# A change to a kernel

A Trainium2 kernel in Tile. Each change is traced through the code before it is run; then its result is given, and at the end why.

## The reference

~~~python
import math
import jax
import jax.numpy as jnp
from jax import lax
import numpy as np
D_MODEL = 1024
BATCH = 1
SEQ = 1024
DEPTH = 1
DEC_BATCH = 1
DEC_SEQ = 256
PAST_LEN = 128
D_CONV = D_MODEL
CONV_WIDTH = 3
D_MLSTM = D_MODEL
N_MLSTM_HEADS = 4
HEAD_DIM = D_MLSTM // N_MLSTM_HEADS
CHUNK = 128
N_GATE_SLOTS = 4
D_IN = 4 * D_CONV + 5 * D_MLSTM + N_GATE_SLOTS * N_MLSTM_HEADS + 2 * D_MODEL
EPS = 1e-6
NEG_BIG = -1e30
kernel_name = "hybrid_conv_mlstm_bidir_encoder"
def rms_norm(x, g):
    xf = x.astype(jnp.float32)
    y = xf * lax.rsqrt(jnp.mean(xf * xf, axis=-1, keepdims=True) + EPS)
    return (y * g.astype(jnp.float32)).astype(x.dtype)
def split_combined(p):
    sizes = [D_CONV, D_CONV, D_CONV, D_CONV,
             D_MLSTM, D_MLSTM, D_MLSTM, D_MLSTM, D_MLSTM,
             N_GATE_SLOTS * N_MLSTM_HEADS,
             2 * D_MODEL]
    idx = []
    acc = 0
    for s in sizes[:-1]:
        acc += s
        idx.append(acc)
    return jnp.split(p, idx, axis=-1)
def centred_dwconv3(u, w, b):
    up = jnp.pad(u, ((0, 0), (1, 1), (0, 0)))
    return up[:, :-2] * w[0] + up[:, 1:-1] * w[1] + up[:, 2:] * w[2] + b
def mlstm_chunkwise(q, k, v, i_pre, f_pre):
    bsz, seq, nh, d = q.shape
    nc = seq // CHUNK
    def chunks4(a):
        return a.reshape(bsz, nc, CHUNK, nh, d).transpose(1, 0, 3, 2, 4)
    def chunks3(a):
        return a.reshape(bsz, nc, CHUNK, nh).transpose(1, 0, 3, 2)
    logf = jax.nn.log_sigmoid(f_pre)
    mask = jnp.tril(jnp.ones((CHUNK, CHUNK), dtype=bool))
    def body(carry, inp):
        C, n, m = carry
        qc, kc, vc, ic, lfc = inp
        b = jnp.cumsum(lfc, axis=-1)
        Dlog = b[..., :, None] - b[..., None, :] + ic[..., None, :]
        Dlog = jnp.where(mask, Dlog, NEG_BIG)
        inter = b + m[..., None]
        m_t = jnp.maximum(jnp.max(Dlog, axis=-1), inter)
        Dexp = jnp.exp(Dlog - m_t[..., None])
        inter_w = jnp.exp(inter - m_t)
        S = jnp.einsum('bhtd,bhsd->bhts', qc, kc) * Dexp
        num = jnp.einsum('bhts,bhsd->bhtd', S, vc) + inter_w[..., None] * jnp.einsum('bhtd,bhde->bhte', qc, C)
        den_raw = jnp.sum(S, axis=-1) + inter_w * jnp.einsum('bhtd,bhd->bht', qc, n)
        den = jnp.maximum(jnp.abs(den_raw), jnp.exp(-m_t))
        h = num / den[..., None]
        bL = b[..., -1]
        a = bL[..., None] - b + ic
        m_new = jnp.maximum(bL + m, jnp.max(a, axis=-1))
        w = jnp.exp(a - m_new[..., None])
        decay = jnp.exp(bL + m - m_new)
        C_new = decay[..., None, None] * C + jnp.einsum('bhs,bhsd,bhse->bhde', w, kc, vc)
        n_new = decay[..., None] * n + jnp.einsum('bhs,bhsd->bhd', w, kc)
        return (C_new, n_new, m_new), h
    init = (jnp.zeros((bsz, nh, d, d), jnp.float32),
            jnp.zeros((bsz, nh, d), jnp.float32),
            jnp.zeros((bsz, nh), jnp.float32))
    _, hs = lax.scan(body, init, (chunks4(q), chunks4(k), chunks4(v), chunks3(i_pre), chunks3(logf)))
    return hs.transpose(1, 0, 3, 2, 4).reshape(bsz, seq, nh, d)
def mixer_layer(x, c, w_ada, b_ada, norm_g, w_in, b_gates, conv_w, conv_b, mh_norm_g,
                w_proj_conv, w_proj_mlstm, w_out):
    bsz, seq, _ = x.shape
    mod = c @ w_ada + b_ada
    shift, scale, gate = jnp.split(mod[:, None, :], 3, axis=-1)
    h = rms_norm(x, norm_g) * (1.0 + scale) + shift
    p = h @ w_in
    cb, cc, cx, cz, q, k, v, o, mz, gpre, gmerge = split_combined(p)
    y_conv = cb * centred_dwconv3(cc * cx, conv_w, conv_b) * jax.nn.silu(cz)
    qf = q.astype(jnp.float32).reshape(bsz, seq, N_MLSTM_HEADS, HEAD_DIM)
    kf = k.astype(jnp.float32).reshape(bsz, seq, N_MLSTM_HEADS, HEAD_DIM) * (HEAD_DIM ** -0.5)
    vf = v.astype(jnp.float32).reshape(bsz, seq, N_MLSTM_HEADS, HEAD_DIM)
    g = gpre.astype(jnp.float32).reshape(bsz, seq, N_GATE_SLOTS, N_MLSTM_HEADS) + b_gates.astype(jnp.float32)
    h_fwd = mlstm_chunkwise(qf, kf, vf, g[:, :, 0], g[:, :, 1])
    h_bwd = jnp.flip(mlstm_chunkwise(jnp.flip(qf, 1), jnp.flip(kf, 1), jnp.flip(vf, 1),
                                     jnp.flip(g[:, :, 2], 1), jnp.flip(g[:, :, 3], 1)), 1)
    hm = h_fwd + h_bwd
    hm = hm * lax.rsqrt(jnp.mean(hm * hm, axis=-1, keepdims=True) + EPS)
    hm = hm * mh_norm_g.astype(jnp.float32).reshape(N_MLSTM_HEADS, HEAD_DIM)
    hm = hm.reshape(bsz, seq, D_MLSTM).astype(x.dtype)
    y_m = jax.nn.sigmoid(o) * hm * jax.nn.silu(mz)
    g_conv, g_mlstm = jnp.split(jax.nn.sigmoid(gmerge), 2, axis=-1)
    merged = g_conv * (y_conv @ w_proj_conv) + g_mlstm * (y_m @ w_proj_mlstm)
    return x + gate * (merged @ w_out)
def setup_inputs(seed: int = 0) -> dict:
    key = jax.random.key(seed)
    ks = jax.random.split(key, 20)
    f32 = jnp.float32
    D = D_MODEL
    nrm = lambda k, shape, s: jax.random.normal(k, shape, f32) * s
    forget_base = 3.0 + jnp.linspace(0.0, 3.0, N_MLSTM_HEADS, dtype=f32)
    b_gates = jnp.stack([
        nrm(ks[0], (DEPTH, N_MLSTM_HEADS), 0.1),
        forget_base + nrm(ks[1], (DEPTH, N_MLSTM_HEADS), 0.1),
        nrm(ks[2], (DEPTH, N_MLSTM_HEADS), 0.1),
        forget_base + nrm(ks[3], (DEPTH, N_MLSTM_HEADS), 0.1),
    ], axis=1)
    return {
        "x_prompt": nrm(ks[4], (BATCH, SEQ, D), 1.0),
        "x_sample": nrm(ks[5], (DEC_BATCH, DEC_SEQ, D), 1.0),
        "c_prompt": nrm(ks[6], (BATCH, D), 1.0),
        "c_sample": nrm(ks[7], (DEC_BATCH, D), 1.0),
        "w_ada": nrm(ks[8], (DEPTH, D, 3 * D), 0.1 * D ** -0.5),
        "b_ada": nrm(ks[9], (DEPTH, 3 * D), 0.02),
        "norm_g": 1.0 + nrm(ks[10], (DEPTH, D), 0.02),
        "w_in": nrm(ks[11], (DEPTH, D, D_IN), D ** -0.5),
        "b_gates": b_gates,
        "conv_w": nrm(ks[12], (DEPTH, CONV_WIDTH, D_CONV), CONV_WIDTH ** -0.5),
        "conv_b": nrm(ks[13], (DEPTH, D_CONV), 0.02),
        "mh_norm_g": 1.0 + nrm(ks[14], (DEPTH, D_MLSTM), 0.02),
        "w_proj_conv": nrm(ks[15], (DEPTH, D_CONV, D), D_CONV ** -0.5),
        "w_proj_mlstm": nrm(ks[16], (DEPTH, D_MLSTM, D), D_MLSTM ** -0.5),
        "w_out": nrm(ks[17], (DEPTH, D, D), D ** -0.5),
        "final_norm_g": 1.0 + nrm(ks[18], (D,), 0.02),
    }
def reference(x_prompt, x_sample, c_prompt, c_sample, w_ada, b_ada, norm_g, w_in, b_gates,
              conv_w, conv_b, mh_norm_g, w_proj_conv, w_proj_mlstm, w_out, final_norm_g):
    def trunk(x, c):
        for l in range(DEPTH):
            x = mixer_layer(x, c, w_ada[l], b_ada[l], norm_g[l], w_in[l], b_gates[l], conv_w[l],
                            conv_b[l], mh_norm_g[l], w_proj_conv[l], w_proj_mlstm[l], w_out[l])
        return rms_norm(x, final_norm_g)
    y_prompt = trunk(x_prompt, c_prompt)
    y_sample = trunk(x_sample, c_sample)
    return (y_prompt, y_sample)
_drawn_inputs = setup_inputs
def setup_inputs(seed=0):
    import zlib
    import numpy as np
    out = dict(_drawn_inputs(seed))
    spreads = {}
    factors = {'b_ada': 6.929,
     'norm_g': 8.0,
     'b_gates': 4.101,
     'conv_b': 172.109,
     'mh_norm_g': 200.0,
     'w_proj_mlstm': 3.117,
     'final_norm_g': 22.149}
    for name, (base, spread) in spreads.items():
        noise = np.random.default_rng([zlib.crc32(name.encode()), seed]).standard_normal(out[name].shape)
        drawn = base * np.exp(spread * noise) if base else spread * noise
        out[name] = jnp.asarray(drawn.astype(out[name].dtype))
    for name, factor in factors.items():
        out[name] = (out[name] * factor).astype(out[name].dtype)
    return out
~~~

## The kernel

This version passes the check below. Parts that the changes do not touch are left out, as marked.

~~~python
from contextlib import ExitStack
from itertools import chain
import concourse.bass as bass
import concourse.tile as tile
from concourse import mybir
from concourse.masks import make_identity
from concourse._compat import with_exitstack
F32 = mybir.dt.float32
F32R = mybir.dt.float32r
AF = mybir.ActivationFunctionType
ALU = mybir.AluOpType
DRAM = bass.MemoryType.DRAM
PSUM = bass.MemoryType.PSUM
P = 128
D = 1024
KT = D // P
# ... lines 17 to 20 left out
NC = T // P
EPS = 1e-6
# ... lines 23 to 31 left out
def fp(ap):
    return ap.bitcast(F32)
class Board:
# ... lines 35 to 37 left out
        def __init__(self, pool, shape, dt, tag, bufs, t=None):
# ... lines 39 to 49 left out
        self.writer, self.readers, self.places = {}, {}, {}
    def buf(self, pool, shape, dt, tag, bufs, t=None):
        b = self.Buf(pool, shape, dt, tag, bufs, t)
        self.places.setdefault((id(pool), tag), []).append(b)
        return b
    def op(self, eng, us, f, r=(), w=(), after=(), low=False, slack=0.0):
        o = self.Op()
        o.eng, o.us, o.f, o.low, o.step, o.n, o.played, o.slack = eng, us, f, low, self.step, len(self.ops), False, slack
        o.before = set(after)
        for t in r:
            if t in self.writer:
                o.before.add(self.writer[t])
        for t in w:
            o.before.update(self.readers.get(t, ()))
            if t in self.writer:
                o.before.add(self.writer[t])
        for t in w:
            self.writer[t], self.readers[t] = o, []
        for t in r:
            if t not in w:
                self.readers.setdefault(t, []).append(o)
        o.before.discard(o)
        o.bufs = list(dict.fromkeys(b for t in (*r, *w) for b in (t if isinstance(t, tuple) else (t,)) if isinstance(b, self.Buf)))
        for b in o.bufs:
            b.users.append(o)
        self.ops.append(o)
        return o
    def order(self):
        free = dict.fromkeys(("PE", "DVE", "ACT", "POOL", "SP"), 0.0)
        lanes = free["SP"] = self.FIRST
        after, count = {}, {}
# ... lines 81 to 85 left out
        spare, turn, left = {}, {}, {}
# ... lines 87 to 93 left out
        at, res = {}, []
# ... lines 95 to 161 left out
):
    nc = tc.nc
    V, A, G, PE = nc.vector, nc.scalar, nc.gpsimd, nc.tensor
    dma = nc.sync.dma_start
# ... lines 166 to 173 left out
    wo = w_out[0].rearrange("(k p) n -> p k n", p=P)
    const = ctx.enter_context(tc.tile_pool(name="const", bufs=1))
    dram = ctx.enter_context(tc.tile_pool(name="dram", bufs=1, space=DRAM))
    pstack = ctx.enter_context(ExitStack())
    psA = pstack.enter_context(tc.tile_pool(name="psA", bufs=2, space=PSUM))
    a_dr = dram.tile([P, P], F32, name="a_dr")
    zc_dr = dram.tile([D, T], F32, name="zc_dr")
    gb_dr = dram.tile([2, D], F32, name="gb_dr")
    yc_dr = [dram.tile([D, T], F32, name="yc_dr" + part) for part in "HL"]
    kn_dr = dram.tile([T, D], F32, name="kn_dr")
    ex_dr = dram.tile([NH * NC // 2, P, 4 * P], F32, name="ex_dr")
    ym_dr = dram.tile([D, T], F32, name="ym_dr")
    og_dr = dram.tile([D, T], F32, name="og_dr")
    th_dr = dram.tile([2 * D, T], F32, name="th_dr")
    qT_dr = dram.tile([D, T], F32, name="qT_dr")
# ... lines 189 to 195 stand in the diff
    G.memset(masks[:], 0.0)
    G.affine_select(out=masks[:, 0, :], in_=masks[:, 0, :], pattern=[[-1, P]], compare_op=ALU.is_ge,
                    fill=NEG, base=0, channel_multiplier=1)
    G.affine_select(out=masks[:, 1, :], in_=masks[:, 1, :], pattern=[[1, P]], compare_op=ALU.is_ge,
                    fill=NEG, base=0, channel_multiplier=-1)
# ... lines 201 to 205 left out
    A.dma_start(rows[0:8, :], c_prompt.rearrange("a (r p) -> (a r) p", p=P))
    A.dma_start(rows[8:16, :], c_sample.rearrange("a (r p) -> (a r) p", p=P))
# ... lines 208 to 218 left out
    def load_pair(pool, src, ca, cb, bufs):
        raws = []
        for j in range(2):
            raw = pool.tile([P, 4, 2 * P], F32, tag="raw", bufs=bufs, name="raw")
# ... lines 223 to 229 left out
    def split_w(pool, src, eng, shape=(P, 4, P)):
        wh = pool.tile(list(shape), F32R, tag="wh", name="wh")
        wl = pool.tile(list(shape), F32R, tag="wl", name="wl")
# ... lines 233 to 235 left out
    s1 = const.tile([P, KT, 2], F32, name="s1")
    shf = const.tile([P, KT, 2], F32, name="shf")
    board = Board()
    op, buf = board.op, board.buf
    hand = ctx.enter_context(ExitStack())
    hand.enter_context(tc.manual_schedule(engines={e.engine for e in (V, A, G, PE, nc.sync)}))
    wp = ctx.enter_context(tc.tile_pool(name="wp", bufs=4))
# ... lines 243 to 255 left out
    def load(kb, dst, src, r, w, low=False):
        op("SP", kb, lambda: dma(dst(), src), r=r, w=w, low=low)
    def store(kb, dst, src, r, w=()):
# ... lines 259 to 261 left out
    def split_op(src, r, shape=(P, 4, P)):
        wh, wl = (buf(wp, list(shape), F32R, nm, 4) for nm in ("wh", "wl"))
        op("ACT", .63, lambda: A.copy(wh[:], src()), r=r, w=[wh])
        op("POOL", 1.4, lambda: G.tensor_tensor(out=wl[:], in0=src(), in1=fp(wh[:]), op=ALU.subtract), r=[*r, wh], w=[wl])
# ... lines 266 to 295 left out
    rst, ssq = (const.tile([P, NC], F32, name=nm) for nm in ("rst", "ssq"))
    GROUPS = [range(0, 3), range(3, 5), range(5, 8), range(8, 10)]
    def both_parts(nm, src, ks=range(4)):
# ... lines 299 to 303 left out
            op("DVE", .83, lambda hi=hi, lo=lo, x=x: V.tensor_tensor(out=lo(), in0=x[:], in1=fp(hi()), op=ALU.subtract),
               r=[(x, 0), (x, 1), bh], w=[bl])
    def combine(out, a, b, o=ALU.subtract):
        for i in range(4):
            op("DVE", .83, lambda i=i: V.tensor_tensor(out=out[i][:], in0=a[i][:], in1=b[i][:], op=o),
               r=[(a[i], 0), (a[i], 1), (b[i], 0), (b[i], 1)], w=[(out[i], 0), (out[i], 1)])
# ... lines 310 to 328 left out
                    op("DVE", 1.3, lambda c=c, x=x, out=out: V.tensor_tensor_reduce(
                        out=out(), in0=x(), in1=x(), op0=ALU.mult,
                        op1=ALU.add, scale=1.0, scalar=0.0, accum_out=ssq[:, c:c + 1]), r=[tok], w=[jt, ("ssq", c)])
# ... lines 332 to 335 left out
            op("DVE", .2, lambda: V.tensor_scalar(out=ssq[:, s], in0=ssq[:, s], scalar1=1.0 / D, scalar2=EPS, op0=ALU.mult,
                                                  op1=ALU.add), r=sq, w=sq)
# ... lines 338 to 348 left out
                op("DVE", .75, lambda c=c, x=x: V.tensor_scalar(out=x(), in0=x(), scalar1=rst[:, c:c + 1], scalar2=None,
                                                                op0=ALU.mult), r=[tok, ("rst", cs[0])], w=[tok])
# ... lines 351 to 365 left out
                    op("DVE", .39 + .1 * len(cs), lambda px=px, dst=dst, d0=d0, sc=sc, sh=sh: V.tensor_scalar(
                        out=dst[:, d0:d0 + tn], in0=px[:, :tn], scalar1=sc, scalar2=sh, op0=ALU.mult, op1=ALU.add),
                       r=[px, tok], w=[(dst, int(d0 > 0))])
# ... lines 369 to 373 left out
        op("DVE", .15, lambda: V.tensor_copy(cz4()[:, :, 0:2], cv_), r=[ctok], w=[ctok])
# ... lines 375 to 398 left out
        half = (lambda i: ident[:, 64 * i:64 * i + 64].rearrange("p (j r) -> p j r", r=32)[:, :, 0:2])
        op("DVE", .15, lambda: V.tensor_tensor(out=sel[:], in0=half(0), in1=half(1), op=ALU.add), w=["sel"])
# ... lines 401 to 423 left out
            op("DVE", .65, lambda: V.tensor_copy(m[:].rearrange("p a b -> p (a b)"), t[:, hf, :]), r=[(t, hf)], w=[m])
# ... lines 425 to 429 left out
        def fetch(*items):
            for it in items:
                board.step = -20
                if it[0] == "x":
                    for c in GROUPS[it[1]]:
                        load_x(c)
                    board.step = -14 if it[1] < 2 else -5
                    norm_x(GROUPS[it[1]])
                elif it[0] == "r":
                    later_rows(True)
                elif it[0] == "w":
                    load_wa(it[1])
                    board.step = -18 + it[1] // 4 * 16
                    if it[1] < 7:
                        adaln(it[1])
                else:
                    early_load(*it)
        fetch(("w", 0), ("x", 0), ("w", 1), ("w", 2), ("r",), ("x", 1), ("w", 3), (0, 8))
        B11, B21, B12, B22 = (xt[jl] for jl in ((0, 0), (1, 0), (0, 1), (1, 1)))
        lows, highs = range(4), range(4, 8)
        for kt in lows:
# ... lines 451 to 460 left out
        for kt in lows:
# ... lines 462 to 466 left out
        for kt in lows:
# ... lines 468 to 500 left out
        at[0] = 12
    def qtile():
        return buf(rp, [P, TH2], F32, "q", 5)
    def big():
        return buf(rp, [P, T], F32, "big", 2)
# ... lines 506 to 510 left out
        A.activation(out, in_, AF.Tanh, bias=zero[:, 0:1], scale=0.5)
    def times_1p(out, th, x):
        V.scalar_tensor_tensor(out=out, in0=th, scalar=1.0, in1=x, op0=ALU.add, op1=ALU.mult)
# ... lines 514 to 535 left out
        def load(self):
            ca, cb = self.cols
            self.raw = [raw_tile() for _ in range(2)]
            for j, raw in enumerate(self.raw):
                if cb == ca + P:
                    load(512, lambda raw=raw: raw[:], win[:, 4 * j:4 * j + 4, ca:ca + 2 * P], (), [(raw, 0), (raw, 1)])
                else:
                    for i, c in enumerate((ca, cb)):
                        load(256, lambda raw=raw, i=i: raw[:, :, i * P:(i + 1) * P], win[:, 4 * j:4 * j + 4, c:c + P],
                             (), [(raw, i)])
# ... lines 546 to 550 left out
        def comb(self, x, y, o=ALU.subtract):
            t = buf(cp, [P, 4, P], F32, "comb", 5)
            op("DVE", .9, lambda: V.tensor_tensor(out=t[:], in0=x(), in1=y(), op=o), r=[x.tok, y.tok], w=[t])
            f = (lambda: t[:])
            f.tok = t
            return f
# ... lines 557 to 583 left out
        def plus(acc, t, dst=None):
            dst = dst or new_q()
            op("DVE", .82, lambda: V.tensor_tensor(out=two(dst()), in0=acc[:, :, 0:TQ], in1=two(t()), op=ALU.add),
               r=[acc, t.tok], w=[dst.tok])
            return dst
        def out(self, i, acc, t, spent=False):
            dst, then = self.o[i]
            if dst is not None:
                dst = dst()
            then(self.plus(acc, t, t if spent and dst is None else dst))
# ... lines 594 to 634 left out
    todo, made, at, lasts = [], {}, [0], []
    def add(st, jobs=None):
        todo.extend((st, i) for i in (range(len(st.jobs)) if jobs is None else jobs))
# ... lines 638 to 642 left out
        st, i = todo[k]
# ... lines 644 to 646 left out
        _, mv, take = st.jobs[i]
        acc = buf(psX, [P, 2, 512], F32, "acc", 3)
# ... lines 649 to 660 left out
    def advance(until):
        for k in range(at[0], until):
            go(k)
        at[0] = until
# ... lines 665 to 703 left out
            op("POOL", 1.65, lambda: G.tensor_tensor(out=dst(), in0=dst(), in1=t(), op=ALU.mult), r=[dst.tok, t.tok], w=[dst.tok])
# ... lines 705 to 738 left out
                    op("POOL", 1.6, lambda: G.tensor_tensor(out=cv().bitcast(F32R), in0=cv(), in1=H(), op=ALU.subtract),
                       r=[cv.tok, H.tok], w=[cv.tok])
# ... lines 741 to 768 left out
        places = [big() for _ in range(2)]
# ... lines 770 to 775 left out
        def parts():
            V.tensor_copy(gw()[:, :, 0:16], graw())
            V.tensor_tensor(out=gw()[:, :, 16:32], in0=graw(), in1=fp(gw()[:, :, 0:16]), op=ALU.subtract)
# ... lines 779 to 794 left out
        gb = Slice(a, lo_)
# ... lines 796 to 801 left out
            op("DVE", .82, lambda ps=ps, g=g: V.tensor_tensor(out=two(g()[0:32, :]), in0=head(ps), in1=two(gb()[0:32, :]), op=ALU.add),
               r=[ps, gb.tok], w=[g.tok])
# ... lines 804 to 816 left out
    def recurrences():
        places = [big(), big()]
# ... lines 819 to 856 left out
        then("DVE", .25)(lambda: V.scalar_tensor_tensor(out=e[:], in0=f, scalar=-1.0, in1=f, op0=ALU.mult, op1=ALU.min))
# ... lines 858 to 896 left out
        def _():
# ... lines 898 to 911 left out
        def _():
# ... lines 913 to 919 left out
        def _():
# ... lines 921 to 925 left out
        def _():
# ... lines 927 to 939 left out
        def _():
# ... lines 941 to 949 left out
        def _():
            for t, sc in ((kind(1), 1.0), (kind(2), -1.0), (kind(3), 1.0), (dv, 1.0)):
                A.activation(t, t, AF.Exp, bias=zero[:, 0:1], scale=sc)
        then("DVE", .2)(lambda: V.tensor_scalar(out=kind(3), in0=kind(3), scalar1=KSC, scalar2=None, op0=ALU.mult))
# ... lines 954 to 956 left out
        acc = (lambda: place[:, 0:2 * P].rearrange("p (s n) -> p s n", s=2))
        tok = (place, 0)
# ... lines 959 to 975 left out
            op("DVE", .3, lambda: V.tensor_scalar(out=acc()[0:1].rearrange("p s n -> p (s n)"), in0=total[0:1, 0:2 * P],
                                                  scalar1=0.5, scalar2=None, op0=ALU.mult), r=[total], w=[tok])
# ... lines 978 to 980 left out
    def weights(i):
# ... lines 982 to 985 left out
        op("POOL", 1.35, lambda: G.tensor_tensor(out=abc(), in0=abc(), in1=masks[:].unsqueeze(2).to_broadcast([P, 2, 2, P]),
                                                 op=ALU.add), r=[place], w=[place])
        for d in range(2):
            for j in range(2):
                op("ACT", .39, lambda d=d, j=j: A.activation(abc()[:, d, j, :], abc()[:, d, j, :], AF.Exp,
                                                             bias=gx[:, d, 2 * i + j:2 * i + j + 1], scale=1.0),
                   r=[place, "pre"], w=[place])
        store(256, ex_dr[i], lambda: place[:, 0:4 * P], [place])
    sts = {n: gate_pair(n, n + 2, max(i - 2, 0), i == 0) for i, n in enumerate((0, 1, 4, 5, 8, 9))}
# ... lines 995 to 1002 left out
    ends = [len(todo)]
    for n in range(KT):
        add(og_pair(n))
        ends.append(len(todo))
    for j in range(KT):
        for st in conv_pairs(j):
            add(st)
# ... lines 1010 to 1017 stand in the diff
    board.step = at[0]
    recurrences()
    for n in range(KT):
        if n > 1:
            for i in range(NH * NC // 2):
                if i * 6 // (NH * NC // 2) == n - 2:
                    board.step = at[0] + 7 * (i * 6 % (NH * NC // 2)) // (NH * NC // 2)
                    weights(i)
        advance(ends[n + 1])
    advance(ends[9])
# ... lines 1028 to 1102 left out
    class Sweep:
        def __init__(self, h, d, p):
            self.h, self.d, self.i, self.p, self.C = h, d, h % 2, p, None
            self.order, self.first, self.has_state, self.has_query = [], set(), set(), set()
            for c0, n in SEQS[::1 - 2 * d]:
                cs = list(range(c0, c0 + n))[::1 - 2 * d]
# ... lines 1109 to 1114 left out
        def query(self, c, dst, tok):
# ... lines 1116 to 1119 left out
            def mm():
# ... lines 1121 to 1128 left out
            op("ACT", .47, lambda: A.activation(dst(), pq[:, 0:HD + 2], AF.Copy, bias=0.0,
                                                scale=gcol[:, 1, self.d, self.h, c:c + 1]), r=[pq], w=[tok])
# ... lines 1131 to 1190 left out
            def weigh(d):
                inter = 0.0
                if not self.alone(d, c):
                    inter = qcf[:, j, HD:HD + 1] if d == self.d else kept[i][:, slot(d, c), HD:HD + 1]
                V.tensor_tensor_reduce(out=abc[:, d, j, :], in0=pS[:, 0:P], in1=abc[:, d, j, :], op0=ALU.mult,
                                       op1=ALU.add, scale=KSC, scalar=inter, accum_out=den[:, j, d:d + 1])
# ... lines 1197 to 1261 left out
                def gated(db=db, py=py):
                    V.scalar_tensor_tensor(out=og[:, db, :], in0=py[:, :2 * P],
                                           scalar=mhq[:, 2 * h + db:2 * h + db + 1], in1=og[:, db, :],
                                           op0=ALU.mult, op1=ALU.mult)
# ... lines 1266 to 1270 left out
    class Filler:
# ... lines 1272 to 1300 left out
        def unit(self, after):
# ... lines 1302 to 1322 left out
            def mm(part):
                for kt in range(2 * part, 2 * part + 2):
                    wh, wl = (w[:, kt % 4, :] for w in ws[kt // 4])
# ... lines 1326 to 1357 left out
    for s in range(10 * NH + 15):
# ... lines 1359 to 1397 left out
        while fills.at < PACE[s]:
# ... lines 1399 to 1401 left out
        if s == 51:
            raws_m = [raw_tile() for _ in range(2)]
            for j, raw in enumerate(raws_m):
                load(512, lambda raw=raw: raw[:], wpm[:, 4 * j:4 * j + 4, 0:2 * P], (), [raw])
# ... lines 1406 to 1409 left out
        b.open = True
    board.play()
    for b in begun:
        b.open = False
    mstack.close()
# ... lines 1415 to 1422 stand in the diff
        k = len(banks)
        if k % 2 == 0:
            banks.append(buf(*((psO, [P, 2, 512], F32, "acc", 3) if k % 8 < 6 else (psD, [P, 2, 512], F32, "acc", 1))))
        else:
            banks.append(banks[-1])
# ... lines 1428 to 1432 left out
    B11, B21, T2 = (buf(mgp, [P, 2, 4, 512], F32R, nm, 1) for nm in ("b11", "b21", "t2"))
    ob0 = [buf(yq, [P, 2560], F32, tag, 1) for tag in ("y2", "y3")]
    for b in (*mgs[0], *mgs[1], B11, B21, T2, *ob0):
        b.open = True
    def split_into(hi, lo, src, r, wh, wl, eng="DVE"):
        op("ACT", .63, lambda: A.copy(hi(), src()), r=r, w=[wh])
        if eng == "DVE":
# ... lines 1440 to 1471 stand in the diff
        for k in range(4):
            raw = buf(thp, [P, TH2], F32, "th", 3)
            kt = 4 * n + k
            load(320, lambda raw=raw, kt=kt: raw[:], v[:, kt, 0:TH2], (), [raw], True)
            op("ACT", .8, lambda raw=raw, k=k: A.copy(y[0][:, k], raw[:]), r=[raw], w=[(y[0], k)])
            op("DVE", .83, lambda raw=raw, k=k: V.tensor_tensor(out=y[1][:, k], in0=raw[:], in1=fp(y[0][:, k]),
                                                                op=ALU.subtract), r=[raw, (y[0], k)], w=[(y[1], k)])
# ... lines 1479 to 1481 left out
    def block_weights(i):
        if i % 2 == 0:
            raws_of[i // 2] = [raw_tile() for _ in range(2)]
            n2 = blocks[i][1]
            for j, raw in enumerate(raws_of[i // 2]):
                load(512, lambda raw=raw, j=j: raw[:], wpm[:, 4 * j:4 * j + 4, n2 * P:(n2 + 2) * P], (), [raw])
# ... lines 1488 to 1490 left out
    def merge(i, y):
# ... lines 1492 to 1497 left out
        for q in range(2):
            acc, tok = bank()
            qs = slice(q * TQ, (q + 1) * TQ)
            def mm(part, acc=acc, qs=qs):
                for kt in range(2 * part, 2 * part + 2):
                    wh, wl = (w[:, kt % 4, :] for w in ws[kt // 4])
# ... lines 1504 to 1519 left out
    def flat(ap):
        return ap.rearrange("p j (g c) -> p (j g) c", g=2)
    class Tokens:
        def __init__(self, r1, r2, before):
# ... lines 1524 to 1526 left out
            for r in range(2):
                b, p0 = r1[0] // 5 if r == 0 else r2[0] // 5, self.r[r][0] % 5
# ... lines 1529 to 1533 left out
        def out_place(self, r, half):
            if self.before is None:
                b = ob0[r]
                return (lambda: b[:, half * 1024:(half + 1) * 1024].rearrange("p (k c) -> p k c", c=256)), [(b, half, j) for j in range(2)]
            ap, toks = self.before.places[r, half]
            return (lambda: ap()[:, 0:2 * self.n]), toks
        def load_x(self, r, half):
            ap, toks = self.out_place(r, half)
# ... lines 1542 to 1545 left out
        def splits(self, nm, place):
            ap, toks = place
            self.ws[nm] = []
            for j in range(self.n):
                wh, wl = (buf(wp, [P, 4, P], F32R, t, 4) for t in ("wh", "wl"))
                tok = [toks[j]] if len(toks) == self.n else toks
                split_into(lambda wh=wh: wh[:], lambda wl=wl: wl[:], lambda j=j: ap()[:, :, j * P:(j + 1) * P], tok, wh, wl)
                self.ws[nm].append((wh, wl))
        def comb(self, out, a, b, o=ALU.subtract, pool=False):
            e = G if pool else V
            op("POOL" if pool else "DVE", (1.45 if pool else .62) * self.n, lambda: e.tensor_tensor(
                out=out[0](), in0=a[0](), in1=b[0](), op=o), r=[*a[1], *b[1]], w=out[1])
        def sums(self, pool=False):
            t = o_tile("raw")
            self.x1 = (lambda: t[:, 0:4 * self.w].rearrange("p (k c) -> p k c", k=4)), [t]
            p = self.places
            self.comb(self.x1, p[1, 0], p[1, 1], ALU.add, pool)
            self.comb(p[1, 0], p[0, 0], p[1, 0], pool=pool)
            self.comb(p[0, 0], self.x1, p[0, 0])
            return t
# ... lines 1566 to 1582 stand in the diff
        def copy_out(self, dst, tag):
            t = o_tile(tag)
            for j in range(self.n):
                ap, tok = dst[j]
                op("ACT", .57, lambda j=j, ap=ap: A.copy(t[:, j * 512:(j + 1) * 512], ap()), r=[tok], w=[(t, j)])
            return t
# ... lines 1589 to 1592 left out
        def plus(self, t, dst, out=None):
            board.step = step[0] - 2
            ap, toks = self.both(dst)
            out = out or t
            ts, os = ([(x, j) for j in range(self.n)] for x in (t, out))
            op("DVE", .62 * self.n, lambda: V.tensor_tensor(
                out=self.tile(out), in0=ap(), in1=self.tile(t), op=ALU.add), r=[*toks, *ts], w=os)
            return out
        def tile(self, t):
            return t[:, 0:512 * self.n].rearrange("p (j c) -> p j c", c=512)
        def gated(self, r, half, t, src=None, square=True, pool=False):
            board.step = step[0]
            e, eng, us = (G, "POOL", 1.5 * self.n) if pool else (V, "DVE", .62 * self.n)
            g = self.gate(r, half)
            ts = [(t, j) for j in range(self.n)]
            ap, toks = self.both(src) if src else ((lambda: self.tile(t)), ts)
            op(eng, us, lambda: e.tensor_tensor(
                out=self.tile(t), in0=ap(), in1=g[0]().unsqueeze(1).to_broadcast([P, self.n, 512]), op=ALU.mult),
               r=[*toks, g[1]], w=ts)
            oap, otoks = self.out_place(r, half)
            op(eng, us, lambda: e.tensor_tensor(
                out=oap(), in0=oap(), in1=t[:, 0:512 * self.n].rearrange("p (k c) -> p k c", c=256), op=ALU.add),
               r=[*otoks, *ts], w=otoks)
            if square:
                for j in range(self.n):
                    op("ACT", .62, lambda j=j: A.activation(
                        t[:, j * 512:(j + 1) * 512].rearrange("p (g c) -> p g c", g=2), oap()[:, 2 * j:2 * j + 2], AF.Square,
                        bias=zero[:, 0:1], scale=1.0, accum_out=self.ssq[r][:, j, half:half + 1]),
                       r=otoks, w=[(t, j), (self.ssq[r], j, half)])
        def gate(self, r, half):
            if self.r[r][0] >= 8:
                return (lambda: gbs[:, half * 512:(half + 1) * 512]), (gbs, half)
            return gbc[half]
# ... lines 1626 to 1628 left out
        def norm(self, r):
            board.step = step[0] + 4
            n, ssq = self.n, self.ssq[r]
# ... lines 1632 to 1635 left out
            def newton():
                v_, q_, t_ = v[:, 0:n], q[:, 0:n], t[:, 0:n]
# ... lines 1638 to 1645 left out
            for j, c in enumerate(self.r[r]):
                for half in range(2):
                    ap, toks = self.out_place(r, half)
                    mine = toks[j:j + 1] if n == 2 else toks
                    if (r, half) in self.weighed:
                        op("ACT", .62, lambda j=j, ap=ap: A.activation(
                            ap()[:, 2 * j:2 * j + 2], ap()[:, 2 * j:2 * j + 2], AF.Copy, bias=0.0, scale=q[:, j:j + 1]),
                           r=[q, *mine], w=mine)
                    else:
                        op("DVE", .69, lambda j=j, half=half, ap=ap: V.scalar_tensor_tensor(
                            out=ap()[:, 2 * j:2 * j + 2], in0=ap()[:, 2 * j:2 * j + 2], scalar=q[:, j:j + 1],
                            in1=fng[:, half * 512:(half + 1) * 512].rearrange("p (g c) -> p g c", g=2), op0=ALU.mult, op1=ALU.mult),
                           r=[q, *mine, fng], w=mine)
                    op("SP", 256, lambda j=j, half=half, ap=ap, c=c: dma(
                        y_rows(c)[:, half * 512:(half + 1) * 512].rearrange("p (g c) -> p g c", g=2), ap()[:, 2 * j:2 * j + 2]),
                       r=mine)
    ym1 = []
    for i in range(2 * KT):
# ... lines 1664 to 1671 stand in the diff
    def o_tile(tag):
        return buf(wp, [P, 1024], F32, "raw", 3) if tag == "raw" else buf(og, [P, 1024], F32, "o", 2)
    quad0 = Tokens((5, 6), (8, 9), None)
    board.step = 10
    for half in range(2):
# ... lines 1677 to 1681 left out
    quad0.splits("a11", quad0.places[0, 0])
    x1_0 = quad0.sums()
    begun = [x1_0, *(t for w in quad0.ws["a11"] for t in w)]
    for b in begun:
        b.open = True
# ... lines 1687 to 1693 stand in the diff
    small = ctx.enter_context(tc.tile_pool(name="small", bufs=2))
# ... lines 1695 to 1703 stand in the diff
    t3 = fetch("t3")
    for half in range(2):
        op("SP", 256, lambda half=half: dma(gbs[:, half * 512:(half + 1) * 512],
                                            gb_dr[1, half * 512:(half + 1) * 512].partition_broadcast(P)), w=[(gbs, half)])
# ... lines 1708 to 1714 stand in the diff
        st.product(nm, rhs, dst, **kw)
        board.step = step[0] - 1
        step[0] += 1
    def parts(st, *nms, ahead=2):
        board.step = step[0] - 4
        for nm in nms:
            st.splits(nm, place(st, nm))
    def weigh(r, half):
        st.weighed.add((r, half))
        ap, toks = st.out_place(r, half)
        for j in range(st.n):
            mine = toks[j:j + 1] if st.n == 2 else toks
            op("POOL", 1.5, lambda j=j: G.tensor_tensor(
                out=ap()[:, 2 * j:2 * j + 2], in0=ap()[:, 2 * j:2 * j + 2], in1=fng[:, half * 512:(half + 1) * 512].rearrange("p (g c) -> p g c", g=2), op=ALU.mult),
               r=[*mine, fng], w=mine)
    for st, nxt in ((quad0, quad1), (quad1, pair)):
        st.scratch()
        b = st.banks(psO)
        do(st, "a11", B11, b)
        s1 = st.copy_out(b, "raw")
        parts(st, "a12")
        st.rest()
        parts(st, "s2")
        a = st.banks(psO)
        do(st, "a12", B21, a)
        parts(st, "s3")
        c = st.banks(psO)
        do(st, "s2", T2, c)
# ... lines 1743 to 1750 stand in the diff
        u3 = st.plus(u2, e, o_tile("raw"))
        b22 = fetch("b22")
# ... lines 1753 to 1758 stand in the diff
        parts(st, "s4")
        f = st.banks(psO)
# ... lines 1761 to 1773 stand in the diff
            t3 = fetch("t3")
# ... lines 1775 to 1831 stand in the diff
                                                          op=ALU.mult), r=[gb[i][0][1], gate0[1]], w=[(lt, i)])
        op("DVE", .42, lambda i=i, sl=sl: V.tensor_tensor(out=oap()[:, i], in0=oap()[:, i], in1=lt[:, sl], op=ALU.add),
# ... lines 1834 to 1842 stand in the diff
        V.tensor_scalar(out=t, in0=t, scalar1=-0.5, scalar2=1.5, op0=ALU.mult, op1=ALU.add)
        V.tensor_tensor(out=q, in0=t, in1=q, op=ALU.mult)
    op("ACT", .3, lambda: A.activation(q_[:], ms[:], AF.Sqrt, bias=zero[:, 0:1], scale=1.0), r=[ms], w=[q_])
# ... lines 1846 to 1855 stand in the diff
        V.tensor_tensor(out=v[:, 0:1], in0=ssq0[:, 0, 0:1], in1=ssq0[:, 0, 1:2], op=ALU.add)
        V.tensor_scalar(out=v[:, 0:1], in0=v[:, 0:1], scalar1=1.0 / D, scalar2=EPS, op0=ALU.mult, op1=ALU.add)
    op("DVE", .2, means, r=[(ssq0, 0, 0), (ssq0, 0, 1)], w=[v])
    op("ACT", .3, lambda: A.activation(q[:, 0:1], v[:, 0:1], AF.Sqrt, bias=zero[:, 0:1], scale=1.0), r=[v], w=[q])
# ... lines 1860 to 1866 stand in the diff
_INS = ['x_prompt', 'x_sample', 'c_prompt', 'c_sample', 'w_ada', 'b_ada', 'norm_g', 'w_in', 'b_gates',
        'conv_w', 'conv_b', 'mh_norm_g', 'w_proj_conv', 'w_proj_mlstm', 'w_out', 'final_norm_g']
_OUTS = [((1, 1024, 1024), 'float32'), ((1, 256, 1024), 'float32')]
def kernel(**inputs):
    import numpy as _np
# ... lines 1872 to 1881 left out
    for i, (shape, dtype) in enumerate(_OUTS):
# ... lines 1883 to 1888 left out
~~~

## The check

Each version is built for the chip and then run in the instruction-level simulator with its race detector on. The run must end, and the outputs must be finite and agree with the reference within bounds. A version can fail by a data race, a semaphore race, a deadlock, NaN or inf, wrong values, a read of memory that it has not written, or a refusal by the build. The simulator fills memory that was never written with NaN and refuses most reads of bytes that still belong to an earlier tile. Tile gives a tile its slot at its first write; tiles of one tag take their slots in the order in which the code first writes them, while other ready work may be reordered; a deadlock over slots is found when the kernel is built.

## Change 1, to the kernel above

~~~diff
--- before.py
+++ after.py
@@ -189,7 +189,7 @@
     kT_dr = dram.tile([D, T], F32, name="kT_dr")
     v_dr = dram.tile([T, D], F32, name="v_dr")
     p1_dr = dram.tile([2, P, TH2], F32, name="p1_dr")
-    late_dr = {nm: dram.tile([2, P, 4, 512], F32, name=nm + "_dr") for nm in ("t1", "t3", "t4", "b22")}
+    op_dr = {nm: dram.tile([2, P, 4, 512], F32, name=nm + "_dr") for nm in ("b11", "b21", "t2", "t1", "t3", "t4", "b22", "b12")}
     ident = const.tile([P, P], F32, name="ident")
     make_identity(nc, ident[:])
     masks = const.tile([P, 2, P], F32, name="masks")
@@ -1010,8 +1010,44 @@
     ends.append(len(todo))
     for st in head_pairs(range(1, NH)):
         add(st)
+    def out_weights():
+        for k in range(4):
+            places = [big() for _ in range(2)]
+            r11, r12, r21, r22 = raws = [((lambda b=places[i % 2], c=i // 2: b[:, c * 512:(c + 1) * 512]), (places[i % 2], i // 2))
+                                         for i in (0, 1, 2, 3)]
+            for i, (ap, tok) in enumerate(raws):
+                kt, n0 = k + 4 * (i // 2), 512 * (i % 2)
+                load(256, ap, w_out[0, kt * P:(kt + 1) * P, n0:n0 + 512], (), [tok], True)
+            for _ in range(1 + 2 * (k == 0)):
+                yield
+            def parts(nm, x):
+                wh, wl = (buf(wp, [P, 4, P], F32R, t, 4) for t in ("wh", "wl"))
+                def flat(t):
+                    return t[:].rearrange("p a b -> p (a b)")
+                op("ACT", .63, lambda: A.copy(flat(wh), x[0]()), r=[x[1]], w=[wh])
+                op("POOL", 1.4, lambda: G.tensor_tensor(out=flat(wl), in0=x[0](), in1=fp(flat(wh)), op=ALU.subtract),
+                   r=[x[1], wh], w=[wl])
+                for i, t in enumerate((wh, wl)):
+                    op("SP", 256, lambda i=i, t=t, k=k: dma(op_dr[nm][i, :, k], fp(flat(t))), r=[t], low=True)
+            def comb(out, x, y, o=ALU.subtract):
+                op("DVE", .69, lambda: V.tensor_tensor(out=out[0](), in0=x[0](), in1=y[0](), op=o), r=[x[1], y[1]], w=[out[1]])
+            yield parts("b22", r22)
+            yield parts("b12", r12)
+            comb(r22, r22, r12)
+            yield parts("t3", r22)
+            yield parts("b11", r11)
+            comb(r12, r12, r11)
+            yield parts("t1", r12)
+            yield parts("b21", r21)
+            comb(r11, r22, r11, ALU.add)
+            yield parts("t2", r11)
+            comb(r21, r21, r11)
+            yield parts("t4", r21)
     beginning()
-    advance(ends[0] - 10)
+    advance(31)
+    for _ in out_weights():
+        advance(at[0] + 1)
+    advance(ends[0] - 7)
     board.step = at[0]
     gate_inputs()
     advance(ends[0])
@@ -1415,8 +1451,6 @@
     bstack.close()
     psD, psO = (ctx.enter_context(tc.tile_pool(name=nm, bufs=n, space=PSUM)) for nm, n in (("psD", 1), ("psO", 3)))
     mgp = ctx.enter_context(tc.tile_pool(name="mgp", bufs=1))
-    prstack = ctx.enter_context(ExitStack())
-    pr = prstack.enter_context(tc.tile_pool(name="pr", bufs=7))
     zcp = hpstack.enter_context(tc.tile_pool(name="zcp", bufs=2, side="right"))
     banks = []
     def bank():
@@ -1440,32 +1474,10 @@
             op("DVE", .69, lambda: V.tensor_tensor(out=lo(), in0=src(), in1=fp(hi()), op=ALU.subtract), r=[*r, wh], w=[wl])
         else:
             op("POOL", 1.4, lambda: G.tensor_tensor(out=lo(), in0=src(), in1=fp(hi()), op=ALU.subtract), r=[*r, wh], w=[wl])
-    def prepare(k):
-        r11, r12, r21, r22 = raws = [buf(pr, [P, 512], F32, "pr", 7) for _ in range(4)]
-        for i, raw in enumerate(raws):
-            kt, n0 = k + 4 * (i // 2), 512 * (i % 2)
-            load(256, lambda raw=raw: raw[:], w_out[0, kt * P:(kt + 1) * P, n0:n0 + 512], (), [raw], True)
-        def kept_split(dst, x):
-            split_into(lambda: dst[:, 0, k], lambda: dst[:, 1, k], lambda: x[:], [x], (dst, 0, k), (dst, 1, k))
-        def away(nm, x, spent=True):
-            h = buf(pr, [P, 512], F32R, "pr", 7)
-            l = x if spent else buf(pr, [P, 512], F32R, "pr", 7)
-            split_into(lambda: h[:], lambda: l[:].bitcast(F32R), lambda: x[:], [x], h, l)
-            for i, t in enumerate((h, l)):
-                op("SP", 256, lambda i=i, t=t: dma(late_dr[nm][i, :, k], fp(t[:])), r=[t], w=[(nm, i, k)], low=True)
-        def comb(out, x, y, o=ALU.subtract):
-            op("DVE", .69, lambda: V.tensor_tensor(out=out[:], in0=x[:], in1=y[:], op=o), r=[x, y], w=[out])
-        kept_split(B11, r11)
-        kept_split(B21, r21)
-        away("b22", r22, False)
-        comb(r22, r22, r12)
-        comb(r12, r12, r11)
-        comb(r11, r22, r11, ALU.add)
-        away("t1", r12)
-        away("t3", r22)
-        kept_split(T2, r11)
-        comb(r21, r21, r11)
-        away("t4", r21)
+    def fetch_into(b, nm, ks=(0, 2), low=False):
+        for i in range(2):
+            for k in ks:
+                load(512, lambda i=i, k=k: fp(b[:, i, k:k + 2]), op_dr[nm][i, :, k:k + 2], (), [(b, i, k), (b, i, k + 1)], low)
     def second_ym(n):
         y = [buf(hp, [P, 4, TH2], F32R, ("b00", "b10")[n] + part, 1) for part in "HL"]
         v = ym_dr[:].rearrange("(k p) t -> p k t", p=P)
@@ -1566,17 +1578,17 @@
         def rest(self):
             board.step = step[0]
             self.comb(self.places[0, 1], self.places[0, 1], self.places[0, 0])
-        def product(self, nm, rhs, dst, cs=slice(0, 512)):
+        def product(self, nm, rhs, dst, cs=slice(0, 512), start=True, stop=True):
             for j in range(self.n):
                 ap, tok = dst[j]
                 wh, wl = self.ws[nm][j]
                 for k in range(4):
                     def mm(k=k, ap=ap, wh=wh, wl=wl):
                         m = ap()[:, 0:cs.stop - cs.start]
-                        PE.matmul(m, wh[:, k], rhs[:, 0, k, cs], start=k == 0, stop=False)
+                        PE.matmul(m, wh[:, k], rhs[:, 0, k, cs], start=start and k == 0, stop=False)
                         PE.matmul(m, wh[:, k], rhs[:, 1, k, cs], start=False, stop=False)
-                        PE.matmul(m, wl[:, k], rhs[:, 0, k, cs], start=False, stop=k == 3)
-                    op("PE", .72 * (cs.stop - cs.start) / 512, mm, r=[wh, wl, (rhs, 0, k), (rhs, 1, k)] + ([tok] if k else []), w=[tok])
+                        PE.matmul(m, wl[:, k], rhs[:, 0, k, cs], start=False, stop=stop and k == 3)
+                    op("PE", .72 * (cs.stop - cs.start) / 512, mm, r=[wh, wl, (rhs, 0, k), (rhs, 1, k)] + ([tok] if k or not start else []), w=[tok])
         def banks(self, pool):
             b = buf(pool, [P, 2, 512], F32, "acc", 1 if pool is psD else 3)
             return [((lambda j=j: b[:, j]), (b, j)) for j in range(2)][:self.n]
@@ -1664,8 +1676,9 @@
         board.step = i
         if i < 6 and i % 2 == 0 and i < 4:
             ym1.append(second_ym(i // 2))
-        if i in (4, 6, 9, 11):
-            prepare((4, 6, 9, 11).index(i))
+        if i in (5, 7, 9):
+            n_ = (5, 7, 9).index(i)
+            fetch_into((B11, B21, T2)[n_], ("b11", "b21", "t2")[n_], low=True)
         if i + 1 < 2 * KT:
             block_weights(i + 1)
         merge(i, ym0 if i < KT else ym1)
@@ -1687,7 +1700,6 @@
     board.play()
     for b in (*begun, *mgs[0], *mgs[1], B11, B21, T2, *ob0):
         b.open = False
-    prstack.close()
     hpstack.close()
     og = ctx.enter_context(tc.tile_pool(name="og", bufs=1))
     late = ctx.enter_context(tc.tile_pool(name="late", bufs=3, side="right"))
@@ -1695,9 +1707,7 @@
     gbs, fng = (buf(og, [P, D], F32, nm, 1) for nm in ("gbs", "fng"))
     def fetch(nm):
         b = buf(late, [P, 2, 4, 512], F32R, "late", 3)
-        for i in range(2):
-            for k in (0, 2):
-                load(512, lambda i=i, k=k: fp(b[:, i, k:k + 2]), late_dr[nm][i, :, k:k + 2], (), [(b, i, k), (b, i, k + 1)])
+        fetch_into(b, nm)
         return b
     quad1 = Tokens((0, 1), (2, 3), quad0)
     pair = Tokens((7,), (4,), quad1)
@@ -1708,7 +1718,7 @@
     t1, t4 = fetch("t1"), fetch("t4")
     load(512, lambda: fng[:], final_norm_g.partition_broadcast(P), (), [fng], True)
     def place(st, nm):
-        return {"a11": st.places[0, 0], "a12": st.places[0, 1], "a22": st.places[1, 1], "s1": getattr(st, "x1", None),
+        return {"a11": st.places[0, 0], "a12": st.places[0, 1], "a22": st.places[1, 1], "a21": st.places[1, 0], "s1": getattr(st, "x1", None),
                 "s2": st.places[0, 0], "s3": st.places[1, 0], "s4": st.places[0, 1]}[nm]
     def do(st, nm, rhs, dst, **kw):
         board.step = step[0]
@@ -1743,8 +1753,6 @@
         u2 = st.plus(s1, c, o_tile("o"))
         st.plus(s1, a)
         st.gated(0, 0, s1)
-        if st is quad1:
-            weigh(0, 0)
         parts(st, "s1")
         e = st.banks(psD)
         do(st, "s3", t3, e)
@@ -1753,6 +1761,8 @@
         parts(st, "a22")
         d = st.banks(psO)
         do(st, "s1", t1, d)
+        if st is quad1:
+            b12 = fetch("b12")
         w = st.plus(u3, d, o_tile("o"))
         st.plus(u2, d)
         st.gated(1, 1, w)
@@ -1761,13 +1771,12 @@
         do(st, "a22", t4, f)
         st.plus(u3, f)
         st.gated(1, 0, u3)
-        if st is quad1:
-            t3 = fetch("t3")
         for r, half in ((0, 0), (1, 0), (1, 1), (0, 1)):
             nxt.load_x(r, half)
         parts(nxt, "a11", ahead=1)
         board.step = step[0] - 1
-        nxt.sums(True)
+        if nxt is quad1:
+            nxt.sums()
         g = st.banks(psO)
         do(st, "s4", b22, g)
         if st is quad0:
@@ -1775,57 +1784,40 @@
         st.norm(1)
         st.plus(u2, g)
         st.gated(0, 1, u2)
-        if st is quad1:
-            weigh(0, 1)
         st.norm(0)
     st = pair
     st.scratch()
-    banks_ = [buf(pool, [P, 2, 512], F32, "acc", 1 if pool is psD else 3) for pool in (psO, psO, psO, psD)]
-    b, d, c, a, f, e, *gb = [[((lambda t=t, i=i: t[:, i]), (t, i))] for t in banks_ for i in range(2)]
+    banks_ = [buf(pool, [P, 2, 512], F32, "acc", 1 if pool is psD else 3) for pool in (psO, psO, psO)]
+    p0, p1, p2, _, *gb = [[((lambda t=t, i=i: t[:, i]), (t, i))] for t in banks_ for i in range(2)]
     def out(eng, ap, half, toks, c):
         q = y_rows(c)[:, half * 512:(half + 1) * 512].rearrange("p (g c) -> p g c", g=2)
         if eng == "ACT":
             op("ACT", .1, lambda: A.dma_start(q, ap()), r=toks)
         else:
             op("SP", 256, lambda: dma(q, ap()), r=toks)
-    do(st, "a11", B11, b)
-    s1 = st.copy_out(b, "raw")
-    parts(st, "s1", "s2")
-    do(st, "s1", t1, d)
-    t4 = fetch("t4")
-    parts(st, "a12")
-    do(st, "s2", T2, c)
-    st.rest()
-    u2 = st.plus(s1, c, o_tile("o"))
-    u4 = st.plus(u2, d, o_tile("raw"))
-    st.gated(0, 1, u4, square=False, pool=True)
-    parts(st, "s3")
-    do(st, "a12", B21, a)
-    st.plus(s1, a)
-    st.gated(0, 0, s1)
+    def both_halves(r, lhs, rhs, dst, **kw):
+        for i in range(2):
+            do(st, lhs[i], rhs[i], dst, start=i == 0, stop=i == 1, **kw)
+    left, right = ("a11", "a12"), ("a21", "a22")
+    parts(st, "a12", "a21", "a22")
+    both_halves(0, left, (B11, B21), p0)
+    st.gated(0, 0, o_tile("raw"), p0)
     weigh(0, 0)
-    parts(st, "s4")
-    do(st, "s3", t3, f)
-    u3 = st.plus(u2, f, o_tile("raw"))
-    w = st.plus(u3, d, o_tile("o"))
-    st.gated(1, 1, w)
-    weigh(1, 1)
-    st.gated(1, 0, u3, square=False)
-    parts(st, "a22")
-    do(st, "s4", b22, e)
-    t = o_tile("o")
-    st.gated(0, 1, t, e)
-    weigh(0, 1)
+    both_halves(1, right, (B11, B21), p1)
+    st.gated(1, 0, o_tile("raw"), p1)
+    weigh(1, 0)
+    both_halves(0, left, (b12, b22), p2)
+    st.gated(0, 1, o_tile("raw"), p2)
     ms, q_, t_ = (buf(small, [P, 1], F32, "l" + nm, 1) for nm in "mqt")
     ssq, ssq0 = st.ssq[1], st.ssq[0]
-    op("DVE", .1, lambda: V.tensor_scalar(out=ms[:], in0=ssq[:, 0, 1:2], scalar1=1.0 / D, scalar2=EPS, op0=ALU.mult,
-                                          op1=ALU.add), r=[(ssq, 0, 1)], w=[ms])
+    op("DVE", .1, lambda: V.tensor_scalar(out=ms[:], in0=ssq[:, 0, 0:1], scalar1=1.0 / D, scalar2=EPS, op0=ALU.mult,
+                                          op1=ALU.add), r=[(ssq, 0, 0)], w=[ms])
     lt = o_tile("raw")
-    oap, otoks = st.out_place(1, 0)
-    hap, htoks = st.out_place(1, 1)
-    gate0 = st.gate(1, 0)
+    oap, otoks = st.out_place(1, 1)
+    hap, htoks = st.out_place(1, 0)
+    gate0 = st.gate(1, 1)
     for i in range(2):
-        do(st, "a22", t4, gb[i], cs=slice(256 * i, 256 * i + 256))
+        both_halves(1, right, (b12, b22), gb[i], cs=slice(256 * i, 256 * i + 256))
         board.step = step[0] - 2
         sl = slice(256 * i, 256 * i + 256)
         op("DVE", .37, lambda i=i, sl=sl: V.tensor_tensor(out=lt[:, sl], in0=gb[i][0][0]()[:, 0:256], in1=gate0[0]()[:, sl],
@@ -1834,9 +1826,9 @@
            r=[*otoks, (lt, i)], w=otoks)
         op("DVE", .42, lambda i=i, sl=sl: V.tensor_tensor_reduce(
             out=lt[:, sl], in0=oap()[:, i], in1=oap()[:, i], op0=ALU.mult, op1=ALU.add, scale=1.0, scalar=0.0,
-            accum_out=ssq[:, 0, 2 * i:2 * i + 1]), r=otoks, w=[(lt, i), (ssq, 0, 2 * i)])
-        op("DVE", .1, lambda i=i: V.scalar_tensor_tensor(out=ms[:], in0=ssq[:, 0, 2 * i:2 * i + 1], scalar=1.0 / D, in1=ms[:],
-                                                         op0=ALU.mult, op1=ALU.add), r=[(ssq, 0, 2 * i), ms], w=[ms])
+            accum_out=ssq[:, 0, 1 + i:2 + i]), r=otoks, w=[(lt, i), (ssq, 0, 1 + i)])
+        op("DVE", .1, lambda i=i: V.scalar_tensor_tensor(out=ms[:], in0=ssq[:, 0, 1 + i:2 + i], scalar=1.0 / D, in1=ms[:],
+                                                         op0=ALU.mult, op1=ALU.add), r=[(ssq, 0, 1 + i), ms], w=[ms])
     def newton(v, q, t):
         V.reciprocal(q, q)
         V.scalar_tensor_tensor(out=t, in0=q, scalar=q, in1=v, op0=ALU.mult, op1=ALU.mult)
@@ -1846,10 +1838,10 @@
     op("DVE", .4, lambda: newton(ms[:], q_[:], t_[:]), r=[ms, q_], w=[q_, t_])
     op("ACT", .57, lambda: A.activation(hap(), hap(), AF.Copy, bias=0.0, scale=q_[:, 0:1]), r=[q_, *htoks], w=htoks)
     op("DVE", .69, lambda: V.scalar_tensor_tensor(
-        out=oap(), in0=oap(), scalar=q_[:, 0:1], in1=fng[:, 0:512].rearrange("p (g c) -> p g c", g=2), op0=ALU.mult,
+        out=oap(), in0=oap(), scalar=q_[:, 0:1], in1=fng[:, 512:1024].rearrange("p (g c) -> p g c", g=2), op0=ALU.mult,
         op1=ALU.mult), r=[q_, fng, *otoks], w=otoks)
-    out("ACT", hap, 1, htoks, 4)
-    out("SP", oap, 0, otoks, 4)
+    out("ACT", hap, 0, htoks, 4)
+    out("SP", oap, 1, otoks, 4)
     board.step = step[0] - 2
     v, q, t = (buf(small, [P, 2], F32, nm, 2) for nm in ("v", "q", "t"))
     def means():
@@ -1860,7 +1852,12 @@
     op("DVE", .4, lambda: newton(v[:, 0:1], q[:, 0:1], t[:, 0:1]), r=[v, q], w=[q, t])
     for half in range(2):
         ap, toks = st.out_place(0, half)
-        op("ACT", .57, lambda ap=ap: A.activation(ap(), ap(), AF.Copy, bias=0.0, scale=q[:, 0:1]), r=[q, *toks], w=toks)
+        if half == 0:
+            op("ACT", .57, lambda ap=ap: A.activation(ap(), ap(), AF.Copy, bias=0.0, scale=q[:, 0:1]), r=[q, *toks], w=toks)
+        else:
+            op("DVE", .69, lambda ap=ap: V.scalar_tensor_tensor(
+                out=ap(), in0=ap(), scalar=q[:, 0:1], in1=fng[:, 512:1024].rearrange("p (g c) -> p g c", g=2), op0=ALU.mult,
+                op1=ALU.mult), r=[q, fng, *toks], w=toks)
         out("SP", ap, half, toks, 7)
     board.play()
     hand.close()
~~~

### Trace

1. The hunks, in order.
- `late_dr` becomes `op_dr`: eight DRAM tiles [2, 128, 4, 512] fp32.
- New `out_weights()`: loads `w_out` into "big" tiles, splits into "wh"/"wl", stores to `op_dr`, interleaved with `advance` from job 31; `ends[0] - 10` becomes `ends[0] - 7`.
- Pool `pr` and `prstack` are removed.
- `prepare` is replaced by `fetch_into`, which DMAs into `fp(b[...])`.
- `product` gains `start` and `stop`.
- B11, B21, T2 are fetched at i = 5, 7, 9.
- `fetch` calls `fetch_into`; `place` gains "a21".
- Quad loop: two `weigh` calls go, `b12` is fetched in place of the second `t3`, `nxt.sums()` runs for quad1 only, on VectorE.
- The pair tail becomes four two-part products in three psO tiles; the `ssq` columns, `fng` halves and output halves change.

2. Algebra of `out_weights`. Old: r22 = B22−B12, r12 = B12−B11, t2 = r22+B11, t1 = r12, t3 = r22, t4 = B21−t2. New: b22 and b12 are split before `comb(r22, r22, r12)`; t3 = B22−B12; b11 is split before `comb(r12, r12, r11)`; t1 = B12−B11; `comb(r11, r22, r11, ALU.add)` gives t2; `comb(r21, r21, r11)` gives t4. All values match. Each `parts` declares `r=[x[1]]` and each `comb` declares `w=[out[1]]`, so `o.before.update(self.readers.get(t, ()))` holds every overwrite behind both split reads.

3. Places. raws[i] is `places[i % 2]`, columns (i//2)·512: r11 and r21 in tile 0, r12 and r22 in tile 1, columns up to 1024. `big()` is [P, T], and T = 1024+256 = 1280, so the slices fit. Tokens (tile, 0) and (tile, 1) are distinct. Rows: k = 0 gives kt = 0, 4; k = 3 gives kt = 3, 7, last row 1023.

4. Late binding? `parts` runs inside the `yield` expression; `nm`, `x`, `wh`, `wl`, `flat` are locals of that call, `k=k` is bound by default, and raws bind `b` and `c` by default. In `fetch_into`, `op_dr[nm][i, :, k:k + 2]` is evaluated at the call. Nothing is captured late.

5. Yield count. k = 0 gives 3+8 = 11 yields, k = 1 to 3 give 1+8 = 9 each, total 38, so `at[0]` reaches 69. `advance(ends[0] - 7)` sets `at[0] = until`, so a value below 69 would replay jobs. The lines that size `ends[0]` are left out.

6. Slots. "big" has two slots and each trip holds both; "wh"/"wl" have four and are shared with `split_op`. Trip k releases the last of its tiles after "t4", which needs only free wh/wl slots. A cycle would need another holder of "big" between jobs 31 and 69; line 769 and `recurrences` take theirs in code that appears to run later, and `order` is mostly left out.

7. Operand legality. `A.copy` and GpSimd `subtract` write F32R SBUF tiles, and `comb` reads SBUF only, with both inputs starting at partition 0. The stores and fetches use `fp(...)` on the SBUF side, so source and destination are both fp32; the Trainium skill, "DMA: Bandwidth & Descriptors", restricts casting DMAs to GpSimd, and no cast arises. Runs are 2 KiB on the store and 4 KiB on the fetch.

8. Is the DRAM hand-off ordered? The stores carry `r=[t]` and no `w`; the fetches have `r=()`. The stores are recorded before the `board.play()` above `mstack.close()`, the B11/B21/T2 fetches in the next play, after `bstack.close()`. The board therefore gives no edge. The Trainium skill, "DMA: Bandwidth & Descriptors", warns that a shared queue does not order two DMAs. The order comes from the `op_dr` tiles of pool `dram`, whose accesses Tile tracks: every store is traced before any fetch. All of [i, :, k] for i = 0, 1 and k = 0 to 3 are written for all eight names, so no fetch reads unwritten bytes. `fetch_into` writes tokens (b, i, 0..3), the ones `product` reads.

9. "late" slots, three. Order: t3, t1, t4; quad0: b22 (slot of t3, last used at "s3"), then the refetch in the left-out lines 1775 region. In quad1: b22, then b12 after `do(st, "s1", t1, d)`, taking the slot of t1 or t3. The old count in quad1 was b22 and t3; the new is b22 and b12. With t3 and t1 spent, t4, b22 and b12 are three live tiles. b22 now stays alive through the tail, with no further fetch after it.

10. Pair products. `nxt.sums` is skipped for the pair, so `places` keep the raw A blocks. `parts(nxt, "a11")` ran in the loop. p0 = A11·B11 + A12·B21, p1 = A21·B11 + A22·B21, p2 = A11·B12 + A12·B22, gb = A21·B12 + A22·B22: the four blocks of the plain product. `place` evaluates `getattr(st, "x1", None)`, so the missing `x1` raises nothing. With n = 1, four weight pairs a11, a12, a21, a22 live together against four slots; quad1's "s4" pairs release after `do(st, "s4", b22, g)`, which does not depend on the pair.

11. PSUM. Three tiles give six banks: p0, p1, p2, unused, gb[0], gb[1]. Each group has its own bank. `start` is true only at i = 0, k = 0, and `stop` only at i = 1, k = 3: 24 matmuls with one clear. The Trainium skill, "PSUM — Partial Sum Buffer", says a first matmul clears the bits of its own bank only, so p1's start leaves p0 intact. The second half reads `tok` through `if k or not start`, and `gated` reads `tok` after the last write.

12. Norm of the tail. `gated(1, 0, ...)` squares into `ssq[1][:, 0, 0]`, read by `ms`. `weigh(1, 0)` writes `mine`, behind the square's read. The loop writes columns 1 and 2; the old code used column 2, so it exists. `hap` is half 0, weighed with `fng[:, 0:512]`, scaled and stored as half 0; `oap` is half 1, multiplied by `fng[:, 512:1024]` once. Row 0: half 0 is weighed and gets the ACT copy, half 1 is unweighed and gets `fng[:, 512:1024]`. Both `ssq0` columns are written with `square=True`. For quad1, `norm` branches on `self.weighed`, now empty, so `fng` is applied on the VectorE path.

13. Raw tiles: three `o_tile("raw")` and `lt` share three slots; the first is spent after its Square, so `lt` finds one. SBUF use falls with `pr` gone.

14. Weighing. No printed line shows a fault. Open points are the job count of step 5 and the slot order of steps 6 and 9. The riskiest new access is the fetch from `op_dr` without a board token, closed by the tracked `dram.tile` definition and the earlier `board.play()`. The version is expected to pass.

Verdict before the run: it passes the check (chance of passing: 66 in 100).

### Result

The version passed the check.

## Why change 1 passed

A near version produced NaN or inf:

~~~text
NonfiniteError: b11_dr_77 has 131072 nan elements, 100%
~~~

From that version to this one:

~~~diff
--- before.py
+++ after.py
@@ -1019,5 +1019,5 @@
                 kt, n0 = k + 4 * (i // 2), 512 * (i % 2)
                 load(256, ap, w_out[0, kt * P:(kt + 1) * P, n0:n0 + 512], (), [tok], True)
-            for _ in range(2 - (k > 0)):
+            for _ in range(1 + 2 * (k == 0)):
                 yield
             def parts(nm, x):
@@ -1025,12 +1025,11 @@
                 def flat(t):
                     return t[:].rearrange("p a b -> p (a b)")
-                op("ACT", .63, lambda: A.copy(flat(wh), x[0]()), r=[x[1]], w=[wh], low=True)
+                op("ACT", .63, lambda: A.copy(flat(wh), x[0]()), r=[x[1]], w=[wh])
                 op("POOL", 1.4, lambda: G.tensor_tensor(out=flat(wl), in0=x[0](), in1=fp(flat(wh)), op=ALU.subtract),
-                   r=[x[1], wh], w=[wl], low=True)
+                   r=[x[1], wh], w=[wl])
                 for i, t in enumerate((wh, wl)):
-                    op("SP", 256, lambda i=i, t=t: dma(op_dr[nm][i, :, k], fp(flat(t))), r=[t], low=True)
+                    op("SP", 256, lambda i=i, t=t, k=k: dma(op_dr[nm][i, :, k], fp(flat(t))), r=[t], low=True)
             def comb(out, x, y, o=ALU.subtract):
-                op("DVE", .69, lambda: V.tensor_tensor(out=out[0](), in0=x[0](), in1=y[0](), op=o), r=[x[1], y[1]], w=[out[1]],
-                   low=True)
+                op("DVE", .69, lambda: V.tensor_tensor(out=out[0](), in0=x[0](), in1=y[0](), op=o), r=[x[1], y[1]], w=[out[1]])
             yield parts("b22", r22)
             yield parts("b12", r12)
@@ -1046,5 +1045,5 @@
             yield parts("t4", r21)
     beginning()
-    advance(32)
+    advance(31)
     for _ in out_weights():
         advance(at[0] + 1)
~~~

The most fragile place was the deferred store in `parts`. The board records each lambda and runs it only at `board.play()`, after the generator has finished its loop. `nm`, `x`, `wh` and `wl` are locals of each `parts` call, but `k` belongs to `out_weights`, so a closure reads its last value, 3. The line `lambda i=i, t=t, k=k: dma(op_dr[nm][i, :, k], fp(flat(t)))` binds `k` when the store is recorded, so the four trips fill k = 0 to 3.

The near version lacked `k=k`: all four trips stored to `op_dr[nm][i, :, 3]`, and k = 0, 1, 2 were never written. The message names `b11_dr`, the first tile fetched (i = 5). Its 131072 elements are 128 × 2 × 512, the size of one fetch `[i, :, k:k + 2]`. "100%" fits the slice k = 0:2, which is wholly unwritten; the slice 2:4 would be half written. The message does not name the slice, so this match is likely.

The deciding rule comes from the code: a deferred lambda sees a loop variable's value at play time unless it is bound by default. The NaN is the simulator's fill of unwritten memory. On a chip the fetch would read stale DRAM as weights (not run).

The trace in hindsight. Step 9 has two false statements, neither of which touches the verdict: it places quad0's refetch in left-out lines, though `t3 = fetch("t3")` under `if st is quad0:` is printed, and it says that no fetch follows `b22`, though `b12 = fetch("b12")` does. The old tail also read `b22` already, in `do(st, "s4", b22, e)`. The conclusions of the other steps hold. Step 4 decided it with "`k=k` is bound by default", and step 8 drew the consequence that every [i, :, k] is written before a fetch. The counts hold: 11 + 3 × 9 = 38 yields, 31 + 38 = 69, and 2 × 4 × 3 = 24 matmuls per group. Step 14 named the tokenless fetch as the riskiest access; the near run points at the binding instead. Steps 5 and 6 rested on left-out lines, and step 12 inferred the third `ssq` column from the old code. The pass settles, in the build and the simulator, the job count, the "big" and "late" slot order and the DRAM hand-off.

To carry over. When operations are recorded as lambdas and played later, check that every loop variable used inside a lambda, including one from an enclosing function, is bound by a default argument. For a DRAM staging tile, list the indices written at play time against the slices fetched.
